# A change to a kernel

A Trainium2 kernel in raw Bass. Each change is traced through the code before it is run; then its result is given, and at the end why.

## The inputs

From the reference program:

~~~python
D_MODEL = 1024
BATCH = 1
SEQ = 256
DEPTH = 1
DEC_BATCH = 8
DEC_SEQ = 4
PAST_LEN = 2048
PAGE_SIZE = 128
D_PLE = 256
MIX_A = D_MODEL // 2
MIX_B = D_MODEL - MIX_A
H_A = 4
DV_A = MIX_A // H_A
DK_A = DV_A // 2
H_B = 4
DV_B = MIX_B // H_B
DK_B = DV_B
N_EXPERTS = 32
TOP_K = 4
D_FF = D_MODEL
SWIGLU_LIMIT = 7.0
SWIGLU_ALPHA = 1.702
CHUNK = 64
EXPERT_BLOCK = 128
LN_EPS = 1e-5
NORM_EPS = 1e-6
LB_FLOOR = 1e-20
DEEPNORM_ALPHA = (2 * DEPTH) ** 0.25
DEEPNORM_BETA = (8 * DEPTH) ** -0.25
SPLIT_SIZES = (H_A * DK_A, H_A * DK_A, MIX_A, MIX_A, H_A, H_A, H_B * DK_B, H_B * DK_B, MIX_B, MIX_B)
N_IN = sum(SPLIT_SIZES)
SPLIT_POINTS = tuple(int(s) for s in np.cumsum(SPLIT_SIZES)[:-1])
kernel_name = 'mlstm_hgrn2_moe_deepnorm_step'
~~~

The reference program's inputs, by name, type and shape:

~~~text
x_prompt: float32 [1, 256, 1024]
x_sample: float32 [8, 4, 1024]
state_mlstm_C: float32 [1, 8, 4, 64, 128]
state_mlstm_n: float32 [1, 8, 4, 64]
state_mlstm_m: float32 [1, 8, 4]
state_hgrn_S: float32 [1, 8, 4, 128, 128]
p_prompt: float32 [1, 1, 256, 256]
p_sample: float32 [1, 8, 4, 256]
ln_in_g: float32 [1024]
ln_in_b: float32 [1024]
w_in: float32 [1, 1024, 3592]
mlstm_ig_bias: float32 [1, 4]
mlstm_fg_bias: float32 [1, 4]
mlstm_norm_g: float32 [1, 512]
hgrn_lb_logits: float32 [1, 512]
hgrn_norm_g: float32 [1, 512]
w_out: float32 [1, 1024, 1024]
ln1_g: float32 [1, 1024]
ln1_b: float32 [1, 1024]
w_router: float32 [1, 1024, 32]
b_router: float32 [1, 32]
w_gate: float32 [1, 32, 1024, 1024]
b_gate: float32 [1, 32, 1024]
w_up: float32 [1, 32, 1024, 1024]
b_up: float32 [1, 32, 1024]
w_down: float32 [1, 32, 1024, 1024]
b_down: float32 [1, 32, 1024]
w_ple_gate: float32 [1, 1024, 1024]
w_ple_proj: float32 [1, 256, 1024]
ln2_g: float32 [1, 1024]
ln2_b: float32 [1, 1024]
~~~

## The kernel

This version passes the check below. Parts that the changes do not touch are left out, as marked.

~~~python
from contextlib import ExitStack
import numpy as np
import concourse.bass as bass
from concourse import mybir
F32 = mybir.dt.float32
BF16 = mybir.dt.bfloat16
I32 = mybir.dt.int32
U32 = mybir.dt.uint32
U8 = mybir.dt.uint8
ALU = mybir.AluOpType
ACT = mybir.ActivationFunctionType
AX_X = mybir.AxisListType.X
P = 128
D = 1024
KT = D // P
NP, NSEQ, TS = 256, 8, 4
NS = NSEQ * TS
NT = NP + NS
TILES = [(0, P), (P, P), (NP, NS)]
H = 4
DKA, DV = 64, 128
NE, TOPK = 32, 4
DPLE = 256
BLK = 64
NPAIR = NE // 2
NXP = (NT * TOPK - 1) // BLK // 2 + 1
NEXTRA = 2 * NXP
NBLK = NE + NEXTRA
CHUNKS = [BLK * c for c in range(1, -(-NT // BLK))]
ALPHA = 2.0 ** 0.25
LN_EPS, NORM_EPS, LB_FLOOR = 1e-5, 1e-6, 1e-20
STATE_PAIR0, N_STATES = 1, 6
PLE_UNITS = [(0, 0, 2), (0, 1, 3), (1, 0, 6), (1, 1, 7), (2, 0, 5), (2, 1, 5)]
CB_BANKS = (6, 7, 6, 7, 6)
GATHERS = NPAIR - 2
LIMIT, SWIGLU_ALPHA = 7.0, 1.702
LEVELS = [1, 2, 4, 8, 16, 32, 64]
RING = 12
W_GROUPS = [2056, 1544, 0, 512, 2568, 1024, 3080]
IF_TILE, VW = 8, 129
V_B = 4 * VW
IF_COL = 1536
IN_SLOTS = 4 * len(W_GROUPS)
OUT_SLOT0 = IN_SLOTS
PLE_SLOT0 = OUT_SLOT0 + KT
PRE = PLE_SLOT0 + KT + DPLE // P
PLACES = (5, 6, 0, 1, 2, 3, 7, 4)
NWIDE = len(PLACES)
PER = 3 * KT
USED_PER = PER - 6
CF_IDENT, CF_ONES, CF_TRI, CF_HEAD, CF_PMOD, CF_IOTA, CF_SEQ = 0, 128, 256, 384, 896, 1024, 1088
CF_W = 1096
# ... lines 53 to 71 left out
    def __init__(self, eng, sem):
        self.eng, self.sem, self.n = eng, sem, 0
    def __call__(self, ins):
        self.n += 1
        ins.then_inc(self.sem, 1)
        self.eng.wait_ge(self.sem, self.n)
def trunk_step(nc, a, o):
# ... lines 79 to 85 left out
             a["p_sample"].rearrange("l b t d -> (l b t) d")]
    y_dst = [o[0][0, 0:P, :], o[0][0, P:NP, :], o[1].rearrange("b t d -> (b t) d")]
    with ExitStack() as ctx:
        place = {}
        free = [-(-nc.sbuf_base // 32) * 32]
        def sb(name, shape, dt=F32):
            size = {F32: 4, I32: 4, U32: 4, BF16: 2, U8: 1}[dt]
            for n in shape[1:]:
                size *= n
            place[name] = (free[0], free[0] + size)
            free[0] += -(-size // 32) * 32
            return nc.alloc_sbuf_tensor_at(name, shape, dt, offset=place[name][0])
        def over(name, shape, first, skip, until):
            at, size = place[first][0] + skip, 4
            for n in shape[1:]:
                size *= n
            assert at + size <= place[until][1], (name, at + size - place[until][1])
            return nc.alloc_sbuf_tensor_at(name, shape, F32, offset=at)
        class Semaphores(dict):
            def __missing__(self, name):
                self[name] = ctx.enter_context(nc.semaphore(name))
                return self[name]
        S = Semaphores()
        slot_full = [S[f"slot_full{n}"] for n in range(RING)]
        more_full = [S[f"more_full{n}"] for n in range(2)]
        ring = sb("ring", [P, RING, D])
        xs = sb("xs", [P, 3, D])
        ln_g, ln_b = sb("ln_g", [P, D]), sb("ln_b", [P, D])
        xT = sb("xT", [P, KT, NT])
        cf = sb("cf", [P, CF_W])
# ... lines 116 to 122 left out
        G = sb("G", [P, H, NT])
        KB, QB = sb("KB", [P, H, NT]), sb("QB", [P, H, NT])
        GB, OA = sb("GB", [P, H, NT]), sb("OA", [P, H, NT])
        QK = sb("QK", [P, 4, NT])
        T = [sb("T0", [P, H, NT])]
        EM = sb("EM", [P, H, NT])
        T += [sb(f"T{n}", [P, H, NT]) for n in (1, 2, 3)]
        V = sb("V", [P, 3, V_B + H * DV])
        AB, ABs = sb("AB", [P, H, 3, P]), sb("ABs", [NS, H, NS])
        AA, AAs = sb("AA", [P, H, 3, P]), sb("AAs", [NS, H, NS])
# ... lines 133 to 156 left out
        gate = sb("gate", [P, 3, TOPK])
        oneh = sb("oneh", [P, 3, TOPK, NE])
        pick = sb("pick", [P, 3, NE])
        ex = sb("ex", [P, 4, NE])
        row_of = sb("row_of", [P, 3, NE + 1])
        gate_of = sb("gate_of", [P, 3, NE + 1])
        blk_e = sb("blk_e", [P, NBLK])
        blk_ei, blk_ci = sb("blk_ei", [P, NBLK], I32), sb("blk_ci", [P, NBLK], I32)
        pT = sb("pT", [P, DPLE // P, NT])
        n_exti = sb("n_exti", [P, 1], I32)
        bias3 = sb("bias3", [3 * NE, 3, D], BF16)
        sel = [sb(f"sel{n}", [3 * NE, 2, BLK], BF16) for n in range(2)]
        ext = over("ext", [P, NEXTRA, NE], "rows", 4 * 4 * NT, "rows")
        sel2 = nc.alloc_sbuf_tensor_at("sel2", [NE, D], BF16, offset=place["V"][0] + 8224)
        def view(buf, start, size):
            flat = buf[:, :, :].rearrange("p a b -> p (a b)") if len(buf.shape) == 3 \
                else buf[:, :, :, :].rearrange("p a b c -> p (a b c)")
            return flat[:, start:start + size]
        reset = OA
        va_T = view(AA, 0, H * NT).rearrange("p (h t) -> p h t", h=H)
        ib_T = EM
        qi_w, qg_w = T[3], QB
        UA, UB = view(EM, 0, 9 * DV), view(T[1], 0, 9 * DV)
        HA, HB = T[2], T[3]
        VB = [view(b, 0, NSEQ * DV) for b in (T[1], T[2])]
        KBt = view(AB, 0, 3 * 512).rearrange("p (i n) -> p i n", i=3)
        KAt = view(AA, 0, 3 * 256).rearrange("p (i n) -> p i n", i=3)
        sp_s, cp_s, np_s = view(T[3], 0, 512), view(T[3], 512, 256), view(T[3], 768, 2 + 2 * NSEQ)
        p_in = view(V, 0, 3 * DPLE).rearrange("p (i d) -> p i d", i=3)
        more = [nc.alloc_sbuf_tensor_at(f"more{n}", [P, 2, D], F32, offset=place[b][0]) for n, b in enumerate(("ln_g", "xT"))]
        assert place["ln_b"][1] - place["ln_g"][0] >= 8 * D and place["xT"][1] - place["xT"][0] >= 8 * D
        ln2_g, ln2_b = over("ln2_g", [P, D], "S0", 0, "S0"), over("ln2_b", [P, D], "S0", 4 * D, "S0")
        x1 = over("x1", [P, 3, D], "G", 0, "EM")
        xTe = [over("xTe0", [P, KT, 4 * BLK], "G", 12288, "EM"), over("xTe1", [P, KT, 4 * BLK], "V", 0, "V")]
        g_s = over("g_s", [P, D], "G", 20480, "EM")
        h_s = over("h_s", [P, D], "G", 24576, "EM")
        hTe = over("hTe", [P, KT, 2 * BLK], "G", 28672, "EM")
        y_s = over("y_s", [P, D], "G", 32768, "EM")
        GT = [over(f"GT{n}", [P, NT], "AB", 1152 * n, "AB") for n in range(3)]
        OH = over("OH", [P, 3, 4 * BLK], "AA", 3072, "AA")
        GW = over("GW", [P, 3, 2 * BLK], "AA", 0, "AA")
        ple = over("ple", [P, 3, D], "G", 20480, "EM")
        ps = ctx.enter_context(nc.psum_tensor("ps", [P, 8, 512], F32))
        def wide(t):
            place_n = PLACES[t % NWIDE]
            return ring[:, 2 * place_n:2 * place_n + 2, :] if place_n < 6 else more[place_n - 6]
        def wide_sem(t):
            place_n = PLACES[t % NWIDE]
            return slot_full[2 * place_n] if place_n < 6 else more_full[place_n - 6]
        def wide_full(t):
            place_n = PLACES[t % NWIDE]
            before = len(range(2 * place_n, PRE, RING)) if place_n < 6 else 0
            return 16 * (before + t // NWIDE + 1)
        def by_row(t):
            return t.rearrange("r (k p) -> r p k", k=KT)
        ident = cf[:, CF_IDENT:CF_IDENT + P]
        ones = cf[:, CF_ONES:CF_ONES + P]
# ... lines 214 to 216 left out
        def head_row(h, n=P):
            return cf[0:H, CF_HEAD + h * P:CF_HEAD + h * P + n]
        def mask(n):
            return masks[:, n * P:(n + 1) * P]
        def scores(buf, part=P):
            return buf[0:part, :, 0:3:2, :]
        def flat(buf):
            return buf[:, :, :].rearrange("p h t -> p (h t)")
        def value(i, n, rows=P):
            c, w = (n * VW, VW) if n < H else (V_B + (n - H) * DV, DV)
            return V[0:rows, i, c:c + w]
        def windows(buf):
            return buf.rearrange("p h (b m) -> p h b m", b=NSEQ)[:, :, :, 0:TS]
        num_a = ps[:, 4:8, 0:2 * VW].rearrange("p b (q v) -> p b q v", v=VW)
        num_b = ps[:, 3:6, :].rearrange("p b n -> p (b n)")[:, 0:9 * DV]
        def out_banks(i, half):
            r = TILES[i][1]
            if i < 2:
                return ps[0:r, 2 * i + half, :]
            return ps[64 * half:64 * half + r, 4, :]
        NLV = 2 + len(LEVELS)
        LVL_TILE = {10: 0, 11: 1, 13: 2, 14: 3, 15: 4, 16: 5, 17: 6, 18: 7, 19: 8}
        NPROJ = 29
        rows_iota = cf[:, CF_IOTA:CF_IOTA + BLK]
        N_VB = 2 * H
        block = ctx.enter_context(nc.Block())
        @block.sync
        def _(sp):
            used = [0]
            for i, (_, r) in enumerate(TILES):
                sp.dma_start(xs[0:r, i, :], x_src[i]).then_inc(S[f"x_in{i}"], 16)
                if i == 0:
                    sp.dma_start(ln_g[:, :], a["ln_in_g"].partition_broadcast(P)).then_inc(S["ln1_in"], 16)
                    sp.dma_start(ln_b[:, :], a["ln_in_b"].partition_broadcast(P)).then_inc(S["ln1_in"], 16)
                    sp.dma_start(cf[:, :], a["const_f"]).then_inc(S["const_in"], 16)
            def wide_free(t, j=None):
                if t < NWIDE:
                    place_n = PLACES[t]
                    if place_n == 6:
                        return sp.wait_ge(S["x_norm"], 6)
                    last = PLE_SLOT0 + KT - 1 if place_n == 7 else range(2 * place_n + 1, PRE, RING)[-1]
                    return sp.wait_ge(S["slots_used"], last + 1)
                p, u = divmod(t - NWIDE, PER)
                w, n = divmod(u, KT)
                if n >= KT - 2:
                    sem, count, per = S[("gate_mm", "up_mm", "y_mm")[w]], 4 * (p + 1), 4
                else:
                    sem, count, per = S["slots_used"], PRE + p * USED_PER + w * (KT - 2) + n + 1, USED_PER
                sp.wait_ge(sem, count if j is None else j * per + count)
            def ring_load(src, split):
                n, s = used[0], used[0] % RING
                if n >= RING:
                    sp.wait_ge(S["slots_used"], n - RING + 1)
                dst = ring[:, s, :].rearrange("p (k n) -> p k n", k=2) if split else ring[:, s, :]
                sp.dma_start(dst, src).then_inc(slot_full[s], 16)
                used[0] += 1
# ... lines 273 to 281 left out
            def extra_weights(j, e):
                for t, (w, k, q) in enumerate((w, k, q) for w in range(3) for k in range(KT // 2) for q in range(2)):
                    wide_free(NPAIR * PER + t, j)
                    sp.dma_start(wide(t).rearrange("p k n -> p (k n)"),
                                 w_ex[w][bass.ds(e[q], 1), k, :, :].rearrange("e p n -> p (e n)")
                                 ).then_inc(wide_sem(t), 16)
# ... lines 288 to 295 left out
            for i, (_, r) in enumerate(TILES):
                sp.wait_ge(S["x_norm"], 7 + i)
                sp.dma_start(y_dst[i], xs[0:r, i, :]).then_inc(S["y_out"], 16)
            sp.wait_ge(S["y_out"], 48)
        @block.gpsimd
        def _(pool):
# ... lines 302 to 337 left out
            for j in range(H):
                pool.wait_ge(S["proj_ok"], 22 + j)
                nc.gpsimd.tensor_scalar(OA[:, j, :], OA[:, j, :], gains[:, 0, j:j + 1], None, ALU.mult).then_inc(S["oa_ok"], 1)
            pool.wait_ge(S["decB_ok"], 1)
            pool.wait_ge(S["numB_mm"], 1)
# ... lines 343 to 388 left out
        def _(pe):
            mm = nc.tensor.matmul
            def slot_ready(n):
                pe.wait_ge(slot_full[n % RING], 16 * (n // RING + 1))
            pe.wait_ge(S["const_in"], 16)
            def transpose_x(i, first, bank0, x):
                r = TILES[i][1]
                for q in range(2):
                    n = first + 2 * i + q
                    if n >= 2:
                        pe.wait_ge(S["xT_ok"], n - 1)
                    dst = ps[:, bank0 + q, 0:4 * r].rearrange("p (k t) -> p k t", k=4)
                    for k in range(4):
                        c = 4 * q + k
                        last = nc.tensor.transpose(dst[:, k, :], x[0:r, i, c * P:(c + 1) * P], ident[0:r, 0:r])
                    last.then_inc(S["xt_mm"], 1)
# ... lines 405 to 434 left out
                    pe.sem_inc(S["slots_used"], 1)
            def transpose_p():
                pe.wait_ge(S["p_in"], 48)
                for i, (t0, r) in enumerate(TILES):
                    for g in range(2):
                        last = nc.tensor.transpose(ps[:, 6 + g, t0:t0 + r], p_in[0:r, i, g * P:(g + 1) * P], ident[0:r, 0:r])
                last.then_inc(S["pt_mm"], 1)
# ... lines 442 to 460 left out
            def transpose_v(src, base, bank0):
                for i, (t0, r) in enumerate(TILES):
                    if base + i >= 2:
                        pe.wait_ge(S["v_ok"], base + i - 1)
                    for h in range(H):
                        last = nc.tensor.transpose(ps[0:r, bank0 + i % 2, h * P:(h + 1) * P],
                                                   src[:, h, t0:t0 + r], ident)
                    last.then_inc(S["vt_mm"], 1)
# ... lines 469 to 482 left out
            def spread_rows():
                pe.wait_ge(S["inter_ok"], 1)
                pe.wait_ge(S["v_ok"], 3)
                for h in range(H):
                    mm(ps[:, 4 + h, 0:NT], head_row(h), rows[:, 5, :], start=True, stop=True).then_inc(S["rbc_mm"], 1)
            def key_products():
                pe.wait_ge(S["proj_ok"], 13)
                pe.wait_ge(S["d_ok"], H)
                for h in range(H):
                    g, lo = h // 2, 64 * (h % 2)
                    q, k = QK[lo:lo + 64, g, :], QK[lo:lo + 64, 2 + g, :]
                    mm(ps[:, 4 + h, 0:NP], k[:, 0:P], q[:, 0:NP], start=True, stop=True)
                    mm(ps[:, 4 + h, NP:NP + P], k[:, P:NP], q[:, P:NP], start=True, stop=True)
                    last = mm(ps[0:NS, 4 + h, 384:384 + NS], k[:, NP:NT], q[:, NP:NT], start=True, stop=True)
                last.then_inc(S["qk_mm"], 1)
            def prompt_values(ab, n, i, out):
                if i == 0:
                    return mm(out, ab[:, n % H, 0, :], value(0, n), start=True, stop=True)
                mm(out, ab[:, n % H, 1, :], value(0, n), start=True, stop=False)
                return mm(out, ab[:, n % H, 2, :], value(1, n), start=False, stop=True)
            def prompt_a():
                pe.wait_ge(S["sA_ok"], 1)
                for i in range(2):
                    for h in range(H):
                        last = prompt_values(AA, h, i, num_a[:, 2 * i + h // 2, h % 2, :])
                last.then_inc(S["numA_mm"], 1)
            def sample_a():
                pe.wait_ge(S["v_ok"], 6)
                pe.wait_ge(S["qn_ok"], 1)
                for h in range(H):
                    mm(ps[NS * h:NS * h + NS, 2, 0:VW], AAs[:, h, :], value(2, h, NS), start=True, stop=False)
                for h in range(H):
                    mm(ps[NS * h:NS * h + NS, 2, DV:VW], qn[:, h, :], ones[:, 0:1], start=False, stop=False)
                for b in range(NSEQ):
                    for h in range(H):
                        last = mm(ps[NS * h:NS * h + NS, 2, 0:DV], qi_w[:, h, NS * b:NS * b + NS], C0[:, b, h // 2, :],
                                  start=False, stop=b == NSEQ - 1)
                last.then_inc(S["numA_mm"], 1)
            def prompt_b(i):
                if i == 0:
                    pe.wait_ge(S["lvl_ok"], NLV)
                    pe.wait_ge(S["v_ok"], 6)
                else:
                    pe.wait_ge(S["uA_ok"], 1)
                for h in range(H):
                    prompt_values(AB, H + h, i, ps[:, 3 + i, h * DV:(h + 1) * DV])
            def sample_b():
                pe.wait_ge(S["qgw_ok"], 1)
                pe.wait_ge(S["state_in"], 16 * 9)
                for h in range(H):
                    mm(ps[NS * h:NS * h + NS, 5, 0:DV], ABs[:, h, :], value(2, H + h, NS), start=True, stop=False)
                for b in range(NSEQ):
                    for h in range(H):
                        last = mm(ps[NS * h:NS * h + NS, 5, 0:DV], qg_w[:, h, NS * b:NS * b + NS], S0[:, b, h, :],
                                  start=False, stop=b == NSEQ - 1)
                last.then_inc(S["numB_mm"], 1)
            def transpose_mixed(u, banks, done):
                for i in range(2):
                    for h in range(H):
                        last = nc.tensor.transpose(ps[:, banks[i], h * DV:(h + 1) * DV],
                                                   u[:, (4 * i + h) * DV:(4 * i + h + 1) * DV], ident)
                    last.then_inc(done, 1)
                nc.tensor.transpose(ps[:, banks[2], 0:P], u[:, 8 * DV:9 * DV], ident).then_inc(done, 1)
# ... lines 546 to 581 left out
            def transpose_keys_a():
                pe.wait_ge(S["mixB"], 3)
                for i, (t0, r) in enumerate(TILES):
                    for g in range(2):
                        last = nc.tensor.transpose(ps[0:r, 5 + i // 2, (2 * (i % 2) + g) * P:(2 * (i % 2) + g + 1) * P],
                                                   QK[:, 2 + g, t0:t0 + r], ident)
                last.then_inc(S["kat_mm"], 1)
            def transpose_keys_b():
                pe.wait_ge(S["kd_ok"], 1)
                pe.wait_ge(S["kat_ok"], 3)
                for i, (t0, r) in enumerate(TILES):
                    for h in range(H):
                        last = nc.tensor.transpose(ps[0:r, 5 + i, h * P:(h + 1) * P], T[0][:, h, t0:t0 + r], ident)
                last.then_inc(S["kbt_mm"], 1)
# ... lines 596 to 617 left out
                    pe.sem_inc(S["slots_used"], 1)
            def state_done(last):
                last.then_inc(S["st_mm"], 1)
# ... lines 621 to 668 left out
            def transpose_normed(i):
                pe.wait_ge(S["x_norm"], 4 + i)
                if i == 0:
                    pe.wait_ge(S["r1_ok"], 2)
                transpose_x(i, 6, 0, x1)
# ... lines 674 to 685 left out
            def ranks():
                pe.wait_ge(S["pick_ok"], 3)
                for i, (_, r) in enumerate(TILES):
                    for j in range(i + 1):
                        rj = TILES[j][1]
                        mm(ps[:, 4, P + i * NE:P + (i + 1) * NE], (tri if j == i else ones)[0:rj, :], pick[0:rj, j, :],
                           start=j == 0, stop=j == i)
                for j, (_, r) in enumerate(TILES):
                    last = mm(ps[:, 4, P + 3 * NE:P + 4 * NE], ones[0:r, :], pick[0:r, j, :], start=j == 0, stop=j == 2)
                last.then_inc(S["rank_mm"], 1)
            def ple_bank(i, half, bank):
                lo = 64 * half if i == 2 else 0
                return ps[lo:lo + TILES[i][1], bank, :]
            def ple_gates(k):
                n = PLE_SLOT0 + k
                slot_ready(n)
                for i, half, bank in PLE_UNITS:
                    t0, r = TILES[i]
                    last = mm(ple_bank(i, half, bank), xT[:, k, t0:t0 + r],
                              ring[:, n % RING, half * 512:(half + 1) * 512], start=k == 0, stop=k == KT - 1)
                last.then_inc(S["slots_used"], 1)
            def ple_embeds():
                slots = [PLE_SLOT0 + KT + k for k in range(DPLE // P)]
                pe.wait_ge(S["pT_ok"], 1)
                for n in slots:
                    slot_ready(n)
                for u, (i, half, bank) in enumerate(PLE_UNITS):
                    t0, r = TILES[i]
                    pe.wait_ge(S["ple_sig"], 6 if i == 2 else u + 1)
                    for k, n in enumerate(slots):
                        last = mm(ple_bank(i, half, bank), pT[:, k, t0:t0 + r],
                                  ring[:, n % RING, half * 512:(half + 1) * 512], start=k == 0, stop=k == len(slots) - 1)
                    last.then_inc(S["ple_mm"], 1)
                pe.wait_ge(S["ple_mm"], len(PLE_UNITS))
                pe.sem_inc(S["slots_used"], len(slots))
            def gather(buf, k0, nk, bank, c0, w):
                for k in range(k0, k0 + nk):
                    for i, (_, r) in enumerate(TILES):
                        last = mm(ps[:, bank, (k - k0) * w:(k - k0 + 1) * w], x1[0:r, i, k * P:(k + 1) * P],
                                  OH[0:r, i, c0:c0 + w], start=i == 0, stop=i == 2)
                last.then_inc(S["rows_mm"], 1)
            def gates_to_rows(bank):
                for i, (t0, r) in enumerate(TILES):
                    last = nc.tensor.transpose(ps[:, bank, t0:t0 + r], GW[0:r, i, :], ident[0:r, 0:r])
                last.then_inc(S["gt_mm"], 1)
            def combine_unit(n, gt):
                i, halves = (n // 2, (n % 2,)) if n < 4 else (2, (0, 1))
                t0, r = TILES[i]
                for half in halves:
                    lo = 64 * half if n == 4 else 0
                    last = mm(ps[lo:lo + r, CB_BANKS[n], :], gt[:, t0:t0 + r], y_s[:, half * 512:(half + 1) * 512],
                              start=True, stop=True)
                last.then_inc(S["cb_mm"], 1)
            def products(p, first, bank0, lhs, w, sel_p, after_k, done):
                for half in range(2):
                    mm(ps[:, bank0 + half, :], sel_p[:, :, :].rearrange("p q s -> p (q s)"),
                       bias3[:, w, half * 512:(half + 1) * 512], start=True, stop=False)
                for k in range(KT):
                    tiles = [first + 2 * (k // 2) + q for q in range(2)]
# ... lines 745 to 755 left out
                    after_k(k)
            def x_cols(buf, c0):
                return lambda k, q: buf[:, k, c0 + 64 * q:c0 + 64 * q + 64]
            def h_transposes(p, half, bank):
                pe.wait_ge(S["h_ok"], p * 2 + 2)
                for j in range(4):
                    c = (4 * half + j) * P
                    last = nc.tensor.transpose(ps[:, bank, j * P:(j + 1) * P], y_s[:, c:c + P], ident)
                last.then_inc(S["ht_mm"], 1)
            def nothing(k):
                pass
# ... lines 767 to 790 left out
            def later_rows(p, n):
                g = p // 2 + 1
                pe.wait_ge(S["OH_ok"], g + 1)
                if n < 2:
                    pe.wait_ge(S["cb_added"], 5 * p)
                    if p == 0:
                        pe.wait_ge(S["GT_ok"], 2)
                else:
                    pe.wait_ge(S["xTe_ok"], 4 + 4 * p + n - 1)
                gather(xTe[g % 2], 4 * (p % 2) + n, 1, 6 + n % 2, 0, 256)
            def beside_up(p, k):
                if p < GATHERS and k in (2, 5):
                    later_rows(p, k // 3)
                if k == 4 and STATE_PAIR0 <= p < STATE_PAIR0 + N_STATES:
                    pe.wait_ge(S["y_ok"], p)
                    sample_state(p - STATE_PAIR0)
                if p < GATHERS and k == KT - 1:
                    later_rows(p, 2)
                    later_rows(p, 3)
            pe.wait_ge(S["xT_ok"], 12)
            pe.wait_ge(S["logits_ok"], 2)
            for k in range(KT):
                ple_gates(k)
                if k == 2:
                    ranks()
            pe.wait_ge(S["OH_ok"], 1)
            for n in range(2):
                gather(xTe[0], 4 * n, 4, n, 0, 128)
            ple_embeds()
            for p in range(NPAIR):
                pe.wait_ge(S["xTe_ok"], (2, 4)[p] if p < 2 else 4 + 8 * (p // 2))
                pe.wait_ge(S["sel_ok"], p + 1)
                lhs = x_cols(xTe[p // 2 % 2], 128 * (p % 2))
                products(p, 0, 0, lhs, 0, sel[p % 2], lambda k: beside_gate(p, k), S["gate_mm"])
                pe.wait_ge(S["GT_ok"], min(p, GATHERS) + 2)
                products(p, KT, 2, lhs, 1, sel[p % 2], lambda k: beside_up(p, k), S["up_mm"])
                for half in range(2):
                    h_transposes(p, half, half)
# ... lines 829 to 871 left out
        def _(act):
            step = Steps(act, S["act_steps"])
            def f(out, in_, func, **kw):
                return nc.scalar.activation(out, in_, func, **kw)
            def norm_scale(i, n):
                act.wait_ge(S["ln_var"], n)
                r = TILES[i][1]
                f(mv[0:r, i, 2:3], mv[0:r, i, 1:2], ACT.Sqrt, bias=eps[0:r, 0:1]).then_inc(S["ln_std"], 1)
            def copy_xT(i, first, bank0):
                t0, r = TILES[i]
                for q in range(2):
                    act.wait_ge(S["xt_mm"], first + 2 * i + q + 1)
                    f(xT[:, 4 * q:4 * q + 4, t0:t0 + r], ps[:, bank0 + q, 0:4 * r].rearrange("p (k t) -> p k t", k=4),
                      ACT.Copy).then_inc(S["xT_ok"], 1)
# ... lines 886 to 892 left out
            def copy_values(base, bank0, off, width):
                for i, (_, r) in enumerate(TILES):
                    act.wait_ge(S["vt_mm"], base + i + 1)
                    f(V[0:r, i, off:off + H * width].rearrange("p (h v) -> p h v", v=width)[:, :, 0:DV],
                      ps[0:r, bank0 + i % 2, :].rearrange("p (h v) -> p h v", v=DV), ACT.Copy).then_inc(S["v_ok"], 1)
# ... lines 898 to 900 left out
            def decays(n):
                w = T[n % 2][:, :, :] if n < NLV - 1 else T[n % 2][:, :, 0:NP]
                act.wait_ge(S["sub_ok"], n)
                step(f(w, w, ACT.Abs))
                f(w, w, ACT.Exp, scale=-1.0).then_inc(S["w_ok"], 1)
            for c, (buf, j) in enumerate(dest):
# ... lines 907 to 914 left out
                else:
                    f(buf[:, j, :], ps[:, c % 2, 0:NT], ACT.Copy,
                      scale=DKA ** -0.5 if buf is QK and j >= 2 else 1.0).then_inc(S["proj_ok"], 1)
                if c == 4:
                    act.wait_ge(S["z_ok"], 1)
# ... lines 920 to 983 left out
            def state_out(n):
                act.wait_ge(S["st_mm"], n + 1)
                if n == 0:
                    f(sp_s, ps[:, 5, :], ACT.Copy).then_inc(S["st_ok"], 1)
                elif n == 1:
                    new = ps[:, 6, 0:2 * VW].rearrange("p (g v) -> p g v", g=2)
                    step(f(cp_s.rearrange("p (g v) -> p g v", g=2), new[:, :, 0:DV], ACT.Copy))
                    step(f(np_s[:, 0:2], new[:, :, DV], ACT.Copy))
                    f(np_s[:, 2:2 + 2 * NSEQ], ps[:, 6, 320:320 + 2 * NSEQ], ACT.Copy).then_inc(S["st_ok"], 1)
            def gates(i):
                r = TILES[i][1]
                act.wait_ge(S["top_ok"], i + 1)
                f(gate[0:r, i, :], top_v[0:r, i, 0:TOPK], ACT.Exp, bias=neg_v[0:r, i:i + 1],
                  accum_out=gsum[0:r, i:i + 1]).then_inc(S["gate_exp"], 1)
# ... lines 998 to 1006 left out
            def copy_rows(n, dst, src):
                act.wait_ge(S["rows_mm"], n + 1)
                f(dst, src.rearrange("p (k s) -> p k s", k=dst.shape[1]), ACT.Copy).then_inc(S["xTe_ok"], 1)
            def copy_gates(n, bank):
                act.wait_ge(S["gt_mm"], n + 1)
                f(GT[n % 3][:, :], ps[:, bank, 0:NT], ACT.Copy).then_inc(S["GT_ok"], 1)
            def swish(p):
                act.wait_ge(S["gl_ok"], p + 1)
                f(h_s[:, :], g_s[:, :], ACT.Sigmoid, scale=SWIGLU_ALPHA).then_inc(S["sg_ok"], 1)
            def copy_h(p):
                for half in range(2):
                    act.wait_ge(S["ht_mm"], p * 2 + (half + 1))
                    f(hTe[:, 4 * half:4 * half + 4, :], ps[:, half, :].rearrange("p (j s) -> p j s", j=4),
                      ACT.Copy).then_inc(S["hTe_ok"], 1)
            def copy_y(p):
                act.wait_ge(S["y_mm"], p * 4 + 4)
                f(y_s[:, :], ps[:, 4:6, :].rearrange("p b n -> p (b n)"), ACT.Copy).then_inc(S["y_ok"], 1)
            act.wait_ge(S["slots_used"], PLE_SLOT0 + KT)
            for i, half, bank in PLE_UNITS:
                r, lo = TILES[i][1], 64 * half if i == 2 else 0
                f(ple[0:r, i, half * 512:(half + 1) * 512], ps[lo:lo + r, bank, :], ACT.Sigmoid).then_inc(S["ple_sig"], 1)
            for n in range(2):
                copy_rows(n, xTe[0][:, 4 * n:4 * n + 4, 0:128], ps[:, n, :])
            for p in range(NPAIR):
                if p >= 1:
                    copy_y(p - 1)
                else:
                    for n in range(2):
                        copy_rows(2 + n, xTe[0][:, 4 * n:4 * n + 4, 128:256], ps[:, 4 + n, :])
                    for n in range(2):
# ... lines 1037 to 1063 left out
        def _(dve):
            step = Steps(dve, S["dve_steps"])
# ... lines 1066 to 1069 left out
            def norm_stats(i, n):
                r = TILES[i][1]
                x = xs[0:r, i, :]
                for q in range(2):
                    step(nc.vector.bn_stats(lns[0:r, i, q, :], x[:, q * 512:(q + 1) * 512]))
                if n > 3:
                    dve.wait_ge(S["ln_std"], n - 3)
                nc.vector.bn_aggr(mv[0:r, i, 0:2], lns[0:r, i, :, :].rearrange("p q s -> p (q s)")).then_inc(S["ln_var"], 1)
# ... lines 1078 to 1092 left out
            def norm(i, n):
                norm_stats(i, n)
                norm_apply(i, n)
# ... lines 1096 to 1126 left out
            dve.wait_ge(S["vec_in"], 16 * 6)
            tt(lb[:, 1, :], lb[:, 0, :], lb[:, 0, :], ALU.subtract).then_inc(S["lb_max"], 1)
            dve.wait_ge(S["proj_ok"], 4)
            ts(G[:, :, :], G[:, :, :], -43.5, None, ALU.max).then_inc(S["z_ok"], 1)
            dve.wait_ge(S["lb_exp"], 1)
            step(nc.vector.reciprocal(lb[:, 2, :], lb[:, 1, :]))
# ... lines 1133 to 1152 left out
            def sub(n):
                if n < NLV - 1:
                    half = 1 << (n - 1)
                    if half <= 16:
# ... lines 1157 to 1159 left out
                        tt(w, g, g[:, :, half - 1:half].to_broadcast([P, nb, 2 * half]),
                           ALU.subtract).then_inc(S["sub_ok"], 1)
                    else:
                        nb = NP // (2 * half)
# ... lines 1164 to 1166 left out
                        tt(w, g, g[:, :, :, half - 1:half].to_broadcast([P, H, nb, 2 * half]),
                           ALU.subtract).then_inc(S["sub_ok"], 1)
                else:
                    tt(T[n % 2][:, :, 0:NP], G[:, :, 0:NP], G[:, :, P - 1:P].to_broadcast([P, H, NP]),
                       ALU.subtract).then_inc(S["sub_ok"], 1)
            def mix(n):
                w, x = T[n % 2], T[2 + n % 2]
# ... lines 1174 to 1177 left out
                if half <= 16:
                    def parts(b):
                        return flat(b).rearrange("p (b m) -> p b m", m=2 * half)
                    lo, hi = (slice(None), slice(None), slice(0, half)), (slice(None), slice(None), slice(half, 2 * half))
                else:
                    def parts(b):
                        return b[:, :, 0:NP].rearrange("p h (b m) -> p h b m", m=2 * half)
                    lo = (slice(None),) * 3 + (slice(0, half),)
                    hi = (slice(None),) * 3 + (slice(half, 2 * half),)
                step(tt(parts(x)[lo], parts(KB)[lo], parts(w)[lo], ALU.mult))
                tt(parts(x)[hi], parts(QB)[hi], parts(w)[hi], ALU.mult).then_inc(S["mix_ok"], 1)
                dve.wait_ge(S["mix_ok"], n + 1)
            def take(n):
# ... lines 1191 to 1206 left out
            def gate_rows():
                fl, ir, w, m, b, bm = (rows[:, q, :] for q in (1, 0, 2, 3, 4, 5))
                st = rows[:, :, 0:NT]
                dve.wait_ge(S["proj_ok"], IF_TILE + 1)
                step(ts(ir, ir, r_bias[:, 0:1], None, ALU.add))
                ts(fl, fl, r_bias[:, 1:2], None, ALU.add).then_inc(S["f_rows"], 1)
            def gate_rows2():
                fl, ir, w, m, b, bm = (rows[:, q, :] for q in (1, 0, 2, 3, 4, 5))
# ... lines 1215 to 1233 left out
            def gate_cols():
                dve.wait_ge(S["rcol_mm"], 1)
                step(nc.vector.tensor_copy(cols[:, 0:2, :, :], ps[:, 5, 0:6 * H].rearrange("p (i q h) -> p i q h", i=2, q=3)))
                step(nc.vector.tensor_copy(cols[0:NS, 2, :, :], ps[0:NS, 5, 6 * H:9 * H].rearrange("p (q h) -> p q h", q=3)))
                step(nc.vector.tensor_copy(em_s[:, :], ps[:, 5, 48:49]))
                nc.vector.tensor_copy(inter[:, :, :], ps[:, 5, 64:64 + 2 * (NS + NSEQ)].rearrange("p (g c) -> p g c", g=2)
                                      ).then_inc(S["inter_ok"], 1)
                dve.wait_ge(S["inter_ok"], 1)
# ... lines 1242 to 1254 left out
            def score_decay(h):
                dve.wait_ge(S["rbc_mm"], h + 1)
                step(ts(AA[:, h, 0:2, :].rearrange("p i t -> p (i t)"), ps[:, 4 + h, 0:NP], cols[:, 0, 0, h:h + 1], 0.0, ALU.add, ALU.min))
                step(ts(AA[:, h, 2, :], ps[:, 4 + h, P:NP], cols[:, 1, 0, h:h + 1], 0.0, ALU.add, ALU.min))
                ts(AAs[:, h, :], ps[0:NS, 4 + h, NP:NT], cols[0:NS, 2, 0, h:h + 1], 0.0, ALU.add, ALU.min).then_inc(S["d_ok"], 1)
                dve.wait_ge(S["d_ok"], h + 1)
            sub(1)
# ... lines 1262 to 1291 left out
            def denominators():
                out = den[:, 0:8].rearrange("p (i g q) -> p i g q", i=2, g=2)
                sums_a = num_a[:, :, :, DV].rearrange("p (i g) q -> p i g q", i=2)
                em = cols[:, 0:2, 2, :].rearrange("p i (g q) -> p i g q", g=2)
                dve.wait_ge(S["ssA_ok"], 9)
                step(stt(out, sums_a, -1.0, em, ALU.mult, ALU.max))
                step(tt(out, out, sums_a, ALU.max))
                step(stt(den[:, 8:9], ps[:, 2, DV:VW], -1.0, em_s[:, :], ALU.mult, ALU.max))
                step(tt(den[:, 8:9], den[:, 8:9], ps[:, 2, DV:VW], ALU.max))
                step(ts(den[:, :], den[:, :], 1.0e21, 1.0e-12, ALU.min, ALU.max))
                step(stt(den2[:, :], den[:, :], NORM_EPS, den[:, :], ALU.mult, ALU.mult))
                stt(fac[:, 0:9], sums[:, 0:9], 1.0 / DV, den2[:, :], ALU.mult, ALU.add).then_inc(S["msA_ok"], 1)
            def scale_a():
                dve.wait_ge(S["rA_ok"], 1)
                step(nc.vector.reciprocal(fac[:, 0:9], fac[:, 0:9]))
                step(tt(UA[:, 8 * DV:9 * DV], ps[:, 2, 0:DV], fac[:, 8:9].to_broadcast([P, DV]), ALU.mult))
                tt(UA[:, 0:8 * DV].rearrange("p (b q v) -> p b q v", b=4, q=2), num_a[:, :, :, 0:DV],
                   fac[:, 0:8].rearrange("p (b q) -> p b q", b=4).unsqueeze(3).to_broadcast([P, 4, 2, DV]),
                   ALU.mult).then_inc(S["uA_ok"], 1)
            def scale_b():
                dve.wait_ge(S["rB_ok"], 1)
                step(nc.vector.reciprocal(fac[:, 9:18], fac[:, 9:18]))
                tt(UB.rearrange("p (n v) -> p n v", v=DV), num_b.rearrange("p (n v) -> p n v", v=DV),
                   fac[:, 9:18].unsqueeze(2).to_broadcast([P, 9, DV]), ALU.mult).then_inc(S["uB_ok"], 1)
            def gate_b(j):
                dve.wait_ge(S["gb_sig"], j + 1)
                stt(GB[:, j, :], ps[:, (25 + j) % 2, 0:NT], gains[:, 1, j:j + 1], GB[:, j, :],
                    ALU.mult, ALU.mult).then_inc(S["gb_ok"], 1)
            def mixed(u_mm, banks, gate_t, dst, done):
                for i, (t0, r) in enumerate(TILES):
                    dve.wait_ge(u_mm, i + 1)
                    tt(dst[:, :, t0:t0 + r], ps[:, banks[i], 0:H * r].rearrange("p (h t) -> p h t", h=H),
                       gate_t[:, :, t0:t0 + r], ALU.mult).then_inc(done, 1)
# ... lines 1325 to 1335 left out
            tt(T[0][:, :, NP:NT].rearrange("p h (b t) -> p h b t", b=NSEQ),
               gs[:, :, :, TS - 1:TS].to_broadcast([P, H, NSEQ, TS]), gs, ALU.subtract).then_inc(S["kd_sub"], 1)
            dve.wait_ge(S["kd_exp"], H + 1)
            tt(T[0][:, :, :], T[0][:, :, :], KB[:, :, :], ALU.mult).then_inc(S["kd_ok"], 1)
            def mixer_residual(i):
                r = TILES[i][1]
                for half in range(2):
                    x = xs[0:r, i, half * 512:(half + 1) * 512]
                    dve.wait_ge(S["out_mm"], 2 * i + half + 1)
                    stt(x, x, ALPHA, out_banks(i, half), ALU.mult, ALU.add).then_inc(S["r1_ok"], 1)
                dve.wait_ge(S["r1_ok"], 2 * i + 2)
            dve.wait_ge(S["ln2_in"], 32)
# ... lines 1348 to 1357 left out
            for i, (_, r) in enumerate(TILES):
                dve.wait_ge(S["router_mm"], i + 1)
                tt(logit[0:r, :], ps[0:r, (7, 5, 4)[i], 0:NE], br[0:r, :], ALU.add).then_inc(S["logits_ok"], 1)
                dve.wait_ge(S["logits_ok"], i + 1)
                step(nc.vector.max(top_v[0:r, i, :], logit[0:r, :]))
                step(nc.vector.max_index(top_i[0:r, i, :], top_v[0:r, i, :], logit[0:r, :]))
                ts(neg_v[0:r, i:i + 1], top_v[0:r, i, 0:1], -1.0, None, ALU.mult).then_inc(S["top_ok"], 1)
                step(nc.vector.tensor_copy(top_f[0:r, i, :], top_i[0:r, i, :]))
                step(tt(oneh[0:r, i, :, :], iota[0:r, :].unsqueeze(1).to_broadcast([r, TOPK, NE]),
                        top_f[0:r, i, 0:TOPK].unsqueeze(2).to_broadcast([r, TOPK, NE]), ALU.is_equal))
                nc.vector.tensor_reduce(pick[0:r, i, :], oneh[0:r, i, :, :].rearrange("p k e -> p e k"),
                                        axis=AX_X, op=ALU.add).then_inc(S["pick_ok"], 1)
            dve.wait_ge(S["rank_mm"], 1)
            step(tt(row_of[:, :, 0:NE], ps[:, 4, P:P + 3 * NE].rearrange("p (i e) -> p i e", i=3), pick[:, :, :], ALU.mult))
            step(ts(row_of[:, :, 0:NE], row_of[:, :, 0:NE], -1.0, None, ALU.add))
            step(nc.vector.tensor_copy(ex[:, 3, :], ps[:, 4, P + 3 * NE:P + 4 * NE]))
            def one_hot(g):
                tt(OH[:, :, :].rearrange("p i (e s) -> p i e s", e=4),
                   rows_iota.unsqueeze(1).unsqueeze(1).to_broadcast([P, 3, 4, BLK]),
                   row_of[:, :, 4 * g:4 * g + 4].unsqueeze(3).to_broadcast([P, 3, 4, BLK]), ALU.is_equal).then_inc(S["OH_ok"], 1)
            def gate_matrix(p):
                c0 = 2 * BLK * (p % 2)
                dve.wait_ge(S["OH_ok"], p // 2 + 1)
                tt(GW[:, :, :].rearrange("p i (e s) -> p i e s", e=2),
                   OH[:, :, c0:c0 + 2 * BLK].rearrange("p i (e s) -> p i e s", e=2),
                   gate_of[:, :, 2 * p:2 * p + 2].unsqueeze(3).to_broadcast([P, 3, 2, BLK]), ALU.mult).then_inc(S["GW_ok"], 1)
            def selector(p, buf):
                b = 2 * p
                tt(buf[:, :, :], cf[0:3 * NE, CF_PMOD:CF_PMOD + BLK].unsqueeze(1).to_broadcast([3 * NE, 2, BLK]),
                   blk_e[0:3 * NE, b:b + 2].unsqueeze(2).to_broadcast([3 * NE, 2, BLK]), ALU.is_equal).then_inc(S["sel_ok"], 1)
            def add_shares(p):
                for n in range(5):
                    dve.wait_ge(S["cb_mm"], p * 5 + (n + 1))
                    i, halves = (n // 2, (n % 2,)) if n < 4 else (2, (0, 1))
                    r = TILES[i][1]
                    for half in halves:
                        lo = 64 * half if n == 4 else 0
                        x = xs[0:r, i, half * 512:(half + 1) * 512]
                        last = tt(x, x, ps[lo:lo + r, CB_BANKS[n], :], ALU.add)
                    last.then_inc(S["cb_added"], 1)
            def gate_half(p):
                dve.wait_ge(S["gate_mm"], p * 4 + 4)
                ts(g_s[:, :], ps[:, 0:2, :].rearrange("p b n -> p (b n)"), LIMIT, None, ALU.min).then_inc(S["gl_ok"], 1)
                dve.wait_ge(S["sg_ok"], p + 1)
                tt(g_s[:, :], g_s[:, :], h_s[:, :], ALU.mult).then_inc(S["gs_ok"], 1)
            def up_half(p):
                dve.wait_ge(S["gs_ok"], p + 1)
                for half in range(2):
                    dve.wait_ge(S["up_mm"], p * 4 + (2 * half + 2))
                    c = slice(half * 512, (half + 1) * 512)
                    ts(h_s[:, c], ps[:, 2 + half, :], LIMIT, -LIMIT, ALU.min, ALU.max).then_inc(S["u_ok"], 1)
                    dve.wait_ge(S["u_ok"], p * 2 + (half + 1))
                    stt(by_row(y_s[:, :])[:, 64 * half:64 * half + 64, :], h_s[:, c].rearrange("r (p k) -> r p k", k=KT), 1.0,
                        g_s[:, c].rearrange("r (p k) -> r p k", k=KT), ALU.add, ALU.mult).then_inc(S["h_ok"], 1)
            def add_embeds():
                for u, (i, half, bank) in enumerate(PLE_UNITS):
                    r, lo = TILES[i][1], 64 * half if i == 2 else 0
                    c = slice(half * 512, (half + 1) * 512)
                    dve.wait_ge(S["ple_mm"], u + 1)
                    tt(ple[0:r, i, c], ple[0:r, i, c], ps[lo:lo + r, bank, :], ALU.mult).then_inc(S["ple_mul"], 1)
                for u, (i, half, _) in enumerate(PLE_UNITS):
                    r, c = TILES[i][1], slice(half * 512, (half + 1) * 512)
                    dve.wait_ge(S["ple_mul"], u + 1)
                    tt(xs[0:r, i, c], xs[0:r, i, c], ple[0:r, i, c], ALU.add).then_inc(S["ple_added"], 1)
            def sample_add(n):
                dve.wait_ge(S["vb_used"], n + 1 if n < H else 2 * n - 2)
                old = S0[:, :, n, :] if n < H else C0[:, :, n - H, :]
                dve.wait_ge(S["old_ok"], 3)
                tt(old, old, ps[:, 4:6, :].rearrange("p q (b v) -> p (q b) v", b=4), ALU.add).then_inc(S["sample_added"], 1)
# ... lines 1427 to 1436 left out
            gate_matrix(0)
            step(ts(ex[:, 0, :], ex[:, 3, :], float(CHUNKS[0]), None, ALU.is_gt))
            for c in CHUNKS[1:]:
                step(stt(ex[:, 0, :], ex[:, 3, :], float(c), ex[:, 0, :], ALU.is_gt, ALU.add))
            step(nc.vector.tensor_tensor_scan(ex[:, 1, :], ones[:, 0:NE], ex[:, 0, :], 0.0, ALU.mult, ALU.add))
            step(tt(ext[:, :, :], ex[:, 1, :].unsqueeze(1).to_broadcast([P, NEXTRA, NE]),
                    iota[:, 0:NEXTRA].unsqueeze(2).to_broadcast([P, NEXTRA, NE]), ALU.is_le))
            step(nc.vector.tensor_reduce(blk_e[:, NE:NBLK], ext[:, :, :], axis=AX_X, op=ALU.add))
            step(nc.vector.tensor_copy(blk_ci[:, :], blk_e[:, :]))
            step(ts(ext[:, 0, 0:NEXTRA], blk_e[:, NE:NBLK], float(NE - 1), None, ALU.min))
            step(nc.vector.tensor_copy(blk_ei[:, NE:NBLK], ext[:, 0, 0:NEXTRA]))
            step(ts(ext[:, 0, 0:NXP], iota[:, 0:NXP], 2.0, None, ALU.mult))
            step(tt(ext[:, 1, 0:NXP], ext[:, 0, 0:NXP], ex[:, 1, NE - 1:NE].to_broadcast([P, NXP]), ALU.is_lt))
            step(nc.vector.tensor_reduce(ext[:, 2, 0:1], ext[:, 1, 0:NXP], axis=AX_X, op=ALU.add))
            nc.vector.tensor_copy(n_exti[:, :], ext[:, 2, 0:1]).then_inc(S["pos_ok"], 1)
            for i, (_, r) in enumerate(TILES):
                step(ts(xs[0:r, i, :].rearrange("r (p k) -> r p k", k=KT), by_row(x1[0:r, i, :]), ALPHA, None, ALU.mult))
            for p in range(NPAIR):
                if p == 0:
                    add_embeds()
                    dve.wait_ge(S["ple_added"], len(PLE_UNITS))
                    dve.wait_ge(S["gt_mm"], 1)
                    gate_matrix(1)
                    selector(1, sel[1])
                    dve.wait_ge(S["rows_mm"], 4)
                    dve.wait_ge(S["gt_mm"], 2)
                    one_hot(1)
                    gate_matrix(2)
                else:
# ... lines 1466 to 1513 left out
_INS = ["x_prompt", "x_sample", "state_mlstm_C", "state_mlstm_n", "state_mlstm_m", "state_hgrn_S", "p_prompt",
# ... lines 1515 to 1517 left out
_OUTS = [(1, 256, 1024), (8, 4, 1024), (1, 1, 4, 64, 128), (1, 1, 4, 64), (1, 1, 4), (1, 1, 4, 128, 128),
         (1, 8, 4, 64, 128), (1, 8, 4, 64), (1, 8, 4), (1, 8, 4, 128, 128)]
def kernel(**inputs):
# ... lines 1521 to 1527 left out
    for name, value in given:
        v = _np.ascontiguousarray(value)
        arrays[f"in_{name}"] = v
        aps[name] = nc.dram_tensor(f"in_{name}", v.shape, _mybir.dt.from_np(v.dtype), kind="ExternalInput").ap()
    outs = [nc.dram_tensor(f"out_{n}", shape, _mybir.dt.float32, kind="ExternalOutput").ap()
# ... lines 1533 to 1537 left out
~~~

## The check

Each version is built for the chip and then run in the instruction-level simulator with its race detector on. The run must end, and the outputs must be finite and agree with the reference within bounds. A version can fail by a data race, a semaphore race, a deadlock, NaN or inf, wrong values, a read of memory that it has not written, or a refusal by the build. The simulator fills memory that was never written with NaN and refuses most reads of bytes that still belong to an earlier tile.

## Change 1, to the kernel above

~~~diff
--- before.py
+++ after.py
@@ -95,12 +95,12 @@
             place[name] = (free[0], free[0] + size)
             free[0] += -(-size // 32) * 32
             return nc.alloc_sbuf_tensor_at(name, shape, dt, offset=place[name][0])
-        def over(name, shape, first, skip, until):
-            at, size = place[first][0] + skip, 4
+        def over(name, shape, first, skip, until, dt=F32):
+            at, size = place[first][0] + skip, {F32: 4, BF16: 2}[dt]
             for n in shape[1:]:
                 size *= n
             assert at + size <= place[until][1], (name, at + size - place[until][1])
-            return nc.alloc_sbuf_tensor_at(name, shape, F32, offset=at)
+            return nc.alloc_sbuf_tensor_at(name, shape, dt, offset=at)
         class Semaphores(dict):
             def __missing__(self, name):
                 self[name] = ctx.enter_context(nc.semaphore(name))
@@ -166,6 +166,7 @@
         n_exti = sb("n_exti", [P, 1], I32)
         bias3 = sb("bias3", [3 * NE, 3, D], BF16)
         sel = [sb(f"sel{n}", [3 * NE, 2, BLK], BF16) for n in range(2)]
+        xb_s = sb("xb_s", [3 * NS, D], BF16)
         ext = over("ext", [P, NEXTRA, NE], "rows", 4 * 4 * NT, "rows")
         sel2 = nc.alloc_sbuf_tensor_at("sel2", [NE, D], BF16, offset=place["V"][0] + 8224)
         def view(buf, start, size):
@@ -187,13 +188,15 @@
         assert place["ln_b"][1] - place["ln_g"][0] >= 8 * D and place["xT"][1] - place["xT"][0] >= 8 * D
         ln2_g, ln2_b = over("ln2_g", [P, D], "S0", 0, "S0"), over("ln2_b", [P, D], "S0", 4 * D, "S0")
         x1 = over("x1", [P, 3, D], "G", 0, "EM")
+        xb = over("xb", [P, 2, 3, D], "G", 0, "EM", BF16)
+        xb_m = over("xb_m", [NS, D], "G", 20480, "EM", BF16)
         xTe = [over("xTe0", [P, KT, 4 * BLK], "G", 12288, "EM"), over("xTe1", [P, KT, 4 * BLK], "V", 0, "V")]
         g_s = over("g_s", [P, D], "G", 20480, "EM")
         h_s = over("h_s", [P, D], "G", 24576, "EM")
         hTe = over("hTe", [P, KT, 2 * BLK], "G", 28672, "EM")
         y_s = over("y_s", [P, D], "G", 32768, "EM")
         GT = [over(f"GT{n}", [P, NT], "AB", 1152 * n, "AB") for n in range(3)]
-        OH = over("OH", [P, 3, 4 * BLK], "AA", 3072, "AA")
+        OH = over("OH", [P, 3, 4 * BLK], "AA", 3072, "AA", BF16)
         GW = over("GW", [P, 3, 2 * BLK], "AA", 0, "AA")
         ple = over("ple", [P, 3, D], "G", 20480, "EM")
         ps = ctx.enter_context(nc.psum_tensor("ps", [P, 8, 512], F32))
@@ -720,9 +723,11 @@
                 pe.sem_inc(S["slots_used"], len(slots))
             def gather(buf, k0, nk, bank, c0, w):
                 for k in range(k0, k0 + nk):
-                    for i, (_, r) in enumerate(TILES):
-                        last = mm(ps[:, bank, (k - k0) * w:(k - k0 + 1) * w], x1[0:r, i, k * P:(k + 1) * P],
-                                  OH[0:r, i, c0:c0 + w], start=i == 0, stop=i == 2)
+                    out, cols_k = ps[:, bank, (k - k0) * w:(k - k0 + 1) * w], slice(k * P, (k + 1) * P)
+                    for i in range(2):
+                        for q in range(3):
+                            mm(out, xb[:, i, q, cols_k], OH[:, i, c0:c0 + w], start=i == 0 and q == 0, stop=False)
+                    last = mm(out, xb_s[:, cols_k], OH[0:3 * NS, 2, c0:c0 + w], start=False, stop=True)
                 last.then_inc(S["rows_mm"], 1)
             def gates_to_rows(bank):
                 for i, (t0, r) in enumerate(TILES):
@@ -813,6 +818,7 @@
                 ple_gates(k)
                 if k == 2:
                     ranks()
+            pe.wait_ge(S["split_ok"], 1)
             pe.wait_ge(S["OH_ok"], 1)
             for n in range(2):
                 gather(xTe[0], 4 * n, 4, n, 0, 128)
@@ -1021,6 +1027,7 @@
             def copy_y(p):
                 act.wait_ge(S["y_mm"], p * 4 + 4)
                 f(y_s[:, :], ps[:, 4:6, :].rearrange("p b n -> p (b n)"), ACT.Copy).then_inc(S["y_ok"], 1)
+            act.wait_ge(S["split_ok"], 1)
             act.wait_ge(S["slots_used"], PLE_SLOT0 + KT)
             for i, half, bank in PLE_UNITS:
                 r, lo = TILES[i][1], 64 * half if i == 2 else 0
@@ -1367,9 +1374,24 @@
                         top_f[0:r, i, 0:TOPK].unsqueeze(2).to_broadcast([r, TOPK, NE]), ALU.is_equal))
                 nc.vector.tensor_reduce(pick[0:r, i, :], oneh[0:r, i, :, :].rearrange("p k e -> p e k"),
                                         axis=AX_X, op=ALU.add).then_inc(S["pick_ok"], 1)
+            for i, (_, r) in enumerate(TILES):
+                step(ts(xs[0:r, i, :].rearrange("r (p k) -> r p k", k=KT), by_row(x1[0:r, i, :]), ALPHA, None, ALU.mult))
+            def split(x, rest, parts):
+                step(nc.vector.tensor_copy(parts[0], x))
+                step(tt(rest, x, parts[0], ALU.subtract))
+                step(nc.vector.tensor_copy(parts[1], rest))
+                step(tt(rest, rest, parts[1], ALU.subtract))
+                step(nc.vector.tensor_copy(parts[2], rest))
+            split(x1[0:NS, 2, :], y_s[0:NS, :], [xb_s[0:NS, :], xb_m[:, :], xb_s[2 * NS:3 * NS, :]])
+            step(nc.vector.tensor_copy(xb_s[NS:2 * NS, :], xb_m[:, :]))
+            for i in (1, 0):
+                split(x1[:, i, :], y_s[:, :], [xb[:, i, 2 - q, :] for q in range(3)])
+            dve.sem_inc(S["split_ok"], 1)
             dve.wait_ge(S["rank_mm"], 1)
             step(tt(row_of[:, :, 0:NE], ps[:, 4, P:P + 3 * NE].rearrange("p (i e) -> p i e", i=3), pick[:, :, :], ALU.mult))
             step(ts(row_of[:, :, 0:NE], row_of[:, :, 0:NE], -1.0, None, ALU.add))
+            for q in (1, 2):
+                step(nc.vector.tensor_copy(row_of[q * NS:(q + 1) * NS, 2, :], row_of[0:NS, 2, :]))
             step(nc.vector.tensor_copy(ex[:, 3, :], ps[:, 4, P + 3 * NE:P + 4 * NE]))
             def one_hot(g):
                 tt(OH[:, :, :].rearrange("p i (e s) -> p i e s", e=4),
@@ -1449,8 +1471,6 @@
             step(tt(ext[:, 1, 0:NXP], ext[:, 0, 0:NXP], ex[:, 1, NE - 1:NE].to_broadcast([P, NXP]), ALU.is_lt))
             step(nc.vector.tensor_reduce(ext[:, 2, 0:1], ext[:, 1, 0:NXP], axis=AX_X, op=ALU.add))
             nc.vector.tensor_copy(n_exti[:, :], ext[:, 2, 0:1]).then_inc(S["pos_ok"], 1)
-            for i, (_, r) in enumerate(TILES):
-                step(ts(xs[0:r, i, :].rearrange("r (p k) -> r p k", k=KT), by_row(x1[0:r, i, :]), ALPHA, None, ALU.mult))
             for p in range(NPAIR):
                 if p == 0:
                     add_embeds()
~~~

### Trace

1. Hunks in order.
- `over` gains a `dt` argument, sized at 2 bytes for BF16.
- New tensor `xb_s` [96, 1024] bf16, 2048 B per partition, placed before `ext`.
- `xb` [P,2,3,D] bf16 at G+0, and `xb_m` [32, D] bf16 at G+20480.
- `OH` becomes bf16 at AA+3072.
- `gather` runs 6 matmuls from `xb` plus 1 from `xb_s` with `OH[0:96, 2]`, replacing 3 from `x1`.
- PE and ACT each gain `wait_ge(S["split_ok"], 1)`.
- DVE: the `xs = ALPHA*x1` loop moves up, the `split` calls are added, `sem_inc(split_ok)` follows, and `row_of[0:32, 2, :]` is copied to partitions 32..95.
- The old `xs` loop is removed; it holds no cross-engine wait.

2. Byte layout relative to G. Each [P,4,288] fp32 buffer is 4608 B, so G..EM spans 8 buffers, 36864 B.
- `x1` tile 0 is 0..4095, tile 1 is 4096..8191, tile 2 is 8192..12287.
- `xb[:, i, q]` starts at (3i+q)·2048 and `xb` ends at 12288, so it stays clear of `xTe0` at 12288..20479.
- `xb_m` is 20480..22527, the first half of `ple[:, 0, :]` and of `g_s`.
- `y_s` is 32768..36863 and `ple` is 20480..32767, so they are disjoint.
- All asserts in `over` hold.

3. Does a split overwrite `x1` bytes it still needs?
- Sample split: it reads x1 tile 2 and writes only `xb_s`, `xb_m` and `y_s`.
- i=1: parts are q=2,1,0, that is xb[1,2] at 10240..12287, xb[1,1] at 8192..10239 and xb[1,0] at 6144..8191. The source is 4096..8191. The first two land on tile 2, already consumed. The third lands on tile 1, but `x` is last read by `tt(rest, x, parts[0], ALU.subtract)`, three steps earlier.
- i=0: xb[0,2] at 4096..6143 lands on tile 1, consumed. xb[0,1] at 2048..4095 is written after the subtract. xb[0,0] at 0..2047 comes last.
- No instruction has its input overlapping its output at a shifted address. Each is wrapped in `step`, which waits on its completion. The moved `xs` loop reads all three tiles before any of this.

4. Do other engines still read `x1` when `xb` overwrites it? PE reads it in `transpose_x(i, 6, 0, x1)`. DVE waits `router_mm >= i+1` for i=0..2 before the split. `route` is left out. The router logits come from the normed activations, and `xT` is produced by ACT after `xt_mm` for those transposes. The printed waits point to the transposes being finished once `router_mm` is 3. `gather` was the other printed `x1` reader, and it is replaced. The expert loops at lines 767 to 790 and 829 to 871 are left out; the printed `later_rows` goes through `gather`.

5. Is the moved `xs` write early? `xs` was last read by the second norm on DVE, which produced `x1` before `x_norm` 4..6, on the same engine. The first printed readers of the new `xs` are `add_embeds` and `add_shares`, both later on DVE.

6. `xb_m` against `ple`. ACT writes `ple[0:r, 0, 0:512]` at 20480..22527 with Sigmoid. The new `act.wait_ge(S["split_ok"], 1)` precedes that write. The last `xb_m` read is the stepped copy into `xb_s[NS:2*NS]`, before the increment. The earlier owner of 20480.. is QK (18432..23039 when G, KB, QB, GB hold 0..18431; the order is G, KB, QB, GB, OA, QK, T0, EM).

7. Correction to step 6: OA is 18432..23039, QK is 23040..27647, T0 is 27648..32255 and EM is 32256..36863. So `xb_m` lies on OA and `y_s` on EM.
- OA was written by POOL (`oa_ok`) and serves as a gate in `mixed` on DVE, before the output projection and the second norm.
- EM holds `UA` and `ib_T`, read by PE transposes ahead of `out_mm`, which DVE awaits in `mixer_residual`.
- Both are therefore finished before the router loop.
- In the passing version ACT wrote 20480.. after only `slots_used >= PLE_SLOT0 + KT`; the new writes come earlier but still follow `router_mm` 3.

8. Is `dve.sem_inc(S["split_ok"], 1)` a completion signal? The Trainium skill, page PSUM — Partial Sum Buffer, warns that a sequencer-only increment fires at dispatch, not at completion. Here the preceding `step` ends in `self.eng.wait_ge(self.sem, self.n)`, so the last copy has completed first. The semaphore gets a single increment and both waits ask for 1, so the count is unambiguous.

9. Deadlock? The split needs only DVE's own steps after `pick_ok` 3. PE waits `split_ok` after `ranks()` and the `ple_gates`. ACT's `gates(i)`, which needs `top_ok`, and its `copy_xT` calls sit before the new wait, and DVE needs nothing from ACT between the router loop and the increment. No cycle forms.

10. Operand legality.
- The Trainium skill, page VectorE: DVE Perf Modes, says the back end refuses a `tensor_tensor` whose SBUF inputs start on different partitions.
- In the sample split the subtracts use (`x1[0:32]`, `xb_s[0:32]`) and (`y_s[0:32]`, `xb_m[0:32]`), all starting at partition 0. That is the purpose of `xb_m`.
- The partition-shifting instructions are single-input copies of 32 partitions, 0→32 and 0→64, each starting on a quadrant boundary.
- The matmuls have both operands in bf16, K=128 or K=96 from partition 0, and N=128 or 256.
- `gate_matrix` mixes bf16 `OH` with fp32 `gate_of` into fp32 `GW`; DVE computes in fp32.

11. `row_of` copy: is column 32 written? `row_of` is [P,3,33]. The printed writes cover `[:, :, 0:NE]`. The copy reads `row_of[0:32, 2, :]`, including column NE. The passing `tt` reads `pick[:, :, :]` on all 128 partitions although the router writes only `pick[0:32, 2]`, so an initialising block exists among the left-out lines. Column NE is the "no expert" entry that `blk_e = NE` would select, and it has no printed writer. Whether it is written before this point is not shown; no verdict is drawn from it. If it holds -1 everywhere, the copy leaves it unchanged.

12. Side effects of the duplicated rows. `OH[32:96, 2]` now holds ones. `gates_to_rows` reads `GW[0:r, i]` with r=32 for tile 2, so `GW[32:96, 2]` is not read. In the extra-block path (left out), any recomputation of `OH` from `row_of` inherits the copies, because they are made right after the `-1.0` add.

13. Values. Three bf16 parts carry about 24 mantissa bits. `OH` is 0 or 1, exact in bf16. Accumulation is fp32 in PSUM. For k=0, `start` is set at i=0, q=0 and `stop` on the seventh matmul. For k=1..3 in the same bank, each group opens only after the previous one has closed, so clearing the bank's written-bits harms nothing. `rows_mm` counts are unchanged.

14. Space. Growth is 2048 B per partition; the total cannot be formed because allocations are left out.

15. Weighing. No printed line gives a certain fault. The riskiest new access is `xb` overwriting `x1` in place. It is closed by the order sample, 1, 0 with `2 - q`, by `step` on every instruction, and by `dve.wait_ge(S["router_mm"], i + 1)`. Next is `xb_m` against `ple`, closed by `act.wait_ge(S["split_ok"], 1)`. Open risks are the column NE read in step 11, SBUF room, and the simulator's treatment of aliased names. The forecast is a pass.

Verdict before the run: it passes the check (chance of passing: 66 in 100).

### Result

The version passed the check. It also gave the right result on a Trainium2 chip.

## Why change 1 passed

A near version failed with a data race:

~~~text
RaceCondition: Single-core race (core 0)
WRITE(ple_139) without proper synchronization with prior op READ(xb_m_127) which is DVE instruction #243, but this WRITE is only synchronized with DVE instructions through #234.
Prior Instruction I-6779 : DVE TensorCopy wait:S[dve_steps]>=157 out=[dt.bfloat16@xb_s_118_set+32768:[[1024, 32], [1, 1024]]] in=[dt.bfloat16@xb_m_127_set:[[1024, 32], [1, 1024]]]  update:S[dve_steps]++1
Current Instruction I-5898 : ACT Activation wait:S[slots_used]>=44 out=[dt.float32@ple_139_set:[[3072, 128], [1, 512]]] in=[dt.float32@ps_set+1024:[[4096, 128], [1, 512]], 0, 1, 0] func=ActivationFunctionType.Sigmoid  update:S[ple_sig]++1
~~~

From that version to this one:

~~~diff
--- before.py
+++ after.py
@@ -1028,4 +1028,5 @@
                 act.wait_ge(S["y_mm"], p * 4 + 4)
                 f(y_s[:, :], ps[:, 4:6, :].rearrange("p b n -> p (b n)"), ACT.Copy).then_inc(S["y_ok"], 1)
+            act.wait_ge(S["split_ok"], 1)
             act.wait_ge(S["slots_used"], PLE_SLOT0 + KT)
             for i, half, bank in PLE_UNITS:
~~~

The tightest spot is `xb_m`, the staging buffer for the middle part of the sample split. It lies at G+20480..22527 on partitions 0..31. ACT's first Sigmoid writes `ple[0:r, 0, 0:512]`, 512 fp32, to the same 2048 bytes.

In the kernel above, the wait on `slots_used >= PLE_SLOT0 + KT` (28 + 8 + 8 = 44) was enough, because no `xb_m` existed. That count comes from PE's `ple_gates`. The newest DVE work those wait for in the printed lines is `pick_ok` 3 in `ranks()`, which precedes the split.

The near version shows the gap. I-5898, the Sigmoid with only `S[slots_used]>=44`, is ordered with DVE through #234. I-6779, DVE #243, is the copy from `xb_m` into `xb_s[NS:2 * NS, :]`.

The line `act.wait_ge(S["split_ok"], 1)` closes it. DVE raises `split_ok` only after the last `step`, whose `wait_ge` holds until that instruction completes.

The rule comes from the message and the code: a write over aliased bytes must wait for the other engine's last read. The Trainium skill, page PSUM — Partial Sum Buffer, says a sequencer-only increment alone signals dispatch, not completion; the preceding `step` supplies completion. The effect of the race on a chip is not run.

The trace in hindsight. The forecast was right. Steps 6 and 8 decided it: they found `xb_m` under `ple` and the wait that orders them. Step 6's "QK (18432..23039" is false: that range is OA, and QK is 23040..27647, as step 7 corrected. Step 3's "three steps earlier" holds; step 1's "placed before `ext`" is true only of the order of the source lines, since `ext` lies over `rows`, which was allocated earlier, and it affects nothing. Steps 4, 5, 7, 9 and 11 rested partly on left-out lines: the router matmuls, the second norm's write of `x1`, the `mixed` calls, ACT's order around `gates` and `copy_xT`, and the writer of `row_of` column `NE`. Step 15 ranked the in-place `xb` overwrite first; the near version's run exposed the second-ranked access. The pass settles SBUF room, the column `NE` read and the aliased names, and the chip run confirms the values.

To carry over. When a change places a new scratch tensor over bytes that another engine writes later, check that the writer's existing wait follows the scratch's last read, and not merely earlier work on that engine. A bare `sem_inc` serves as that signal only when a wait that covers the scratch's last read, or an explicit drain, precedes it.
